# A change to a kernel

A Trainium2 kernel in Tile for eight cores. Each change is traced through the code before it is run; then its result is given, and at the end why.

## The inputs

From the reference program:

~~~python
D_MODEL = 1024
BATCH = 1
SEQ = 512
DEPTH = 1
SB_HEADS = 8
SB_HEAD_DIM = 64
SB_BLOCK = 128
DN_HEADS = 4
DN_KEY_DIM = 128
DN_VALUE_DIM = 128
DN_CONV = 4
DN_CHUNK = 64
D_FF = 2816
N_MOD = 9
EPS = 1e-6
SB_W = SB_HEADS * SB_HEAD_DIM
DN_QK_W = DN_HEADS * DN_KEY_DIM
DN_V_W = DN_HEADS * DN_VALUE_DIM
IN_SPLITS = (SB_W, SB_W, SB_W, DN_QK_W, DN_QK_W, DN_V_W, DN_V_W, DN_HEADS, DN_HEADS, D_MODEL, D_MODEL)
IN_WIDTH = 3 * SB_W + 2 * DN_QK_W + 2 * DN_V_W + 2 * DN_HEADS + 2 * D_MODEL
kernel_name = "hybrid_stickbreak_gdn_macaron_adaln"
_drawn_inputs = setup_float32
def setup_float32(seed: int = 0) -> dict:
    key = jax.random.key(0)
    ks = jax.random.split(key, 24)
    nrm = lambda k, shape, fan_in: jax.random.normal(k, shape, jnp.float32) * (fan_in ** -0.5)
    gain = lambda k, shape: 1.0 + 0.02 * jax.random.normal(k, shape, jnp.float32)
    dt = jnp.exp(jax.random.uniform(ks[14], (DEPTH, DN_HEADS), jnp.float32, np.log(1e-3), np.log(1e-1)))
    return {
        "x": jax.random.normal(ks[0], (BATCH, SEQ, D_MODEL), jnp.float32),
        "c": jax.random.normal(ks[1], (BATCH, D_MODEL), jnp.float32),
        "w_ada": nrm(ks[2], (DEPTH, D_MODEL, N_MOD * D_MODEL), D_MODEL),
        "b_ada": 0.02 * jax.random.normal(ks[3], (DEPTH, N_MOD * D_MODEL), jnp.float32),
        "g_ffn1": gain(ks[4], (DEPTH, D_MODEL)),
        "w_ffn1_in": nrm(ks[5], (DEPTH, D_MODEL, 2 * D_FF), D_MODEL),
        "w_ffn1_out": nrm(ks[6], (DEPTH, D_FF, D_MODEL), D_FF),
        "g_mix": gain(ks[7], (DEPTH, D_MODEL)),
        "w_in": nrm(ks[8], (DEPTH, D_MODEL, IN_WIDTH), D_MODEL),
        "g_q_sb": gain(ks[9], (DEPTH, SB_HEAD_DIM)),
        "g_k_sb": gain(ks[10], (DEPTH, SB_HEAD_DIM)),
        "w_conv": nrm(ks[11], (DEPTH, DN_CONV, 2 * DN_QK_W + DN_V_W), DN_CONV),
        "a_log": jnp.log(jax.random.uniform(ks[12], (DEPTH, DN_HEADS), jnp.float32, 1.0, 16.0)),
        "dt_bias": dt + jnp.log(-jnp.expm1(-dt)),
        "g_dn_out": gain(ks[13], (DEPTH, DN_VALUE_DIM)),
        "w_up_sb": nrm(ks[15], (DEPTH, SB_W, D_MODEL), SB_W),
        "w_up_dn": nrm(ks[16], (DEPTH, DN_V_W, D_MODEL), DN_V_W),
        "w_out": nrm(ks[17], (DEPTH, D_MODEL, D_MODEL), D_MODEL),
        "g_ffn2": gain(ks[18], (DEPTH, D_MODEL)),
        "w_ffn2_in": nrm(ks[19], (DEPTH, D_MODEL, 2 * D_FF), D_MODEL),
        "w_ffn2_out": nrm(ks[20], (DEPTH, D_FF, D_MODEL), D_FF),
    }
def setup_float32(seed=0):
    import zlib
    import numpy as np
    out = dict(_drawn_inputs(seed))
    spreads = {}
    factors = {'g_ffn1': 6.603,
     'g_mix': 5.443,
     'g_q_sb': 32.003,
     'g_k_sb': 32.314,
     'g_dn_out': 24.198,
     'g_ffn2': 21.437}
    for name, (base, spread) in spreads.items():
        noise = np.random.default_rng([zlib.crc32(name.encode()), seed]).standard_normal(out[name].shape)
        drawn = base * np.exp(spread * noise) if base else spread * noise
        out[name] = __import__('jax').numpy.asarray(drawn.astype(out[name].dtype))
    for name, factor in factors.items():
        out[name] = (out[name] * factor).astype(out[name].dtype)
    return out
def setup_inputs():
    return {k: jnp.asarray(v).astype(jnp.bfloat16) for k, v in setup_float32(0).items()}
~~~

## The kernel

This version passes the check below. Parts that the changes do not touch are left out, as marked.

~~~python
import numpy as np
import ml_dtypes
import concourse.bass as bass
import concourse.tile as tile
from concourse import mybir
bf = mybir.dt.bfloat16
f32 = mybir.dt.float32
AF = mybir.ActivationFunctionType
ALU = mybir.AluOpType
ACT_E = mybir.EngineType.Activation
SP_E = mybir.EngineType.SP
G8 = [list(range(8))]
EPS = 1e-6
GP = [(0, 2), (2, 4), (4, 8)]
FK = [(0, 128), (128, 128), (256, 96)]
def input_shard_spec():
    ax = ("core_a", "core_b", "hbm")
    return {
        "w_ffn1_out": (None, ax, None),
        "w_ada": (None, ax, None),
        "c": (None, ax),
    }
BANKS = dict(
    pma=[0], pmb=[4], tp=[1, 2, 3, 4], rp=[5], pB=[7], rp2=[4], hp=[4], pab=[0, 5, 6, 1], pa=[2], pb=[3],
    po=[0, 5, 6, 1, 2, 3, 0, 5], pr=[6, 1], pq=[4], pf=[2, 3, 6], wps=[5], wpt=[1],
    pba=[1], pk0=[0], pk1=[4], pk2=[5], pqk=[7], pvz=[6], pgb=[2], pgc=[1], pc=[3], pss=[1], pkk=[4],
    pD0=[1], pD1=[4], pP=[2, 0], ptk=[7], pkq=[5], ptv=[3], pqn=[3], pks=[7], prr=[6], pvt=[1],
    zp=[7, 5, 0], lp=[5, 7, 0], pY=[2, 1], pM=[4], pE=[2], pS=[3], pO=[3], pf_=[4], pys=[2],
    pus=[6, 0], pud=[4, 2], pw=[7, 3], po3=[7, 4, 0], pws=[4, 6])
def _consts():
    i = np.arange(128)
    ident = np.eye(128)
    incl = (i[:, None] <= i[None, :]) * 1.0
    ut = (i[:, None] > i[None, :]) * 1.0
    blk = ((i[:, None] // 64) == (i[None, :] // 64)) * 1.0
    sel = np.zeros((128, 128))
    sel[64 + np.arange(64), np.arange(64)] = 1.0
    nmask = np.where(i[:, None] < i[None, :], 0.0, -1e30)
    lv = []
    for b in (1, 2, 4, 8, 16, 32, 64):
        jb, ib = i[:, None] // b, i[None, :] // b
        lv.append(-1.0 * ((jb % 2 == 0) & (ib == jb + 1)))
    arr = np.concatenate([ident, incl, ut, blk, sel, nmask] + lv + [ident] * 4 + [-ident], axis=1)
    return arr.astype(ml_dtypes.bfloat16), incl.astype(np.float32)
def kernel(tc, ins, outs):
    nc = tc.nc
    V, S, P, T = nc.vector, nc.scalar, nc.gpsimd, nc.tensor
    out = outs[0]
    cb_np, cf_np = _consts()
    cb_d = nc.inline_tensor(cb_np, name="cst_b")
    cf_d = nc.inline_tensor(cf_np, name="cst_f")
    with tc.sbuf_pool(name="sb", bufs=1) as pool, tc.psum_pool(name="ps", bufs=1) as pp, \
            tc.manual_schedule(engines={ACT_E, SP_E, mybir.EngineType.PE, mybir.EngineType.DVE}):
        def st(shape, dt, name, tag=None):
            return pool.tile(shape, dt, name=name, tag=tag or name)
        uses = {}
        def ps(shape, dt, name):
            seq = BANKS[name]
            uses[name] = uses.get(name, -1) + 1
            return pp.tile(shape, dt, name=name, tag="b%d" % seq[uses[name] % len(seq)])
        def mm(o, l, r, a, z, skip=False):
            T.matmul(o, lhsT=l, rhs=r, start=a, stop=z, skip_group_check=skip)
        def keep_warm(rhs, n, name="wps"):
            wps = ps([128, 512], f32, name)
            for _ in range(n):
                mm(wps[:, 0:rhs.shape[1]], rhs[:, 0:128], rhs, True, True)
        def after(load, trig):
            tc.add_manual_dep(load.ins, trig.ins.name,
                              mybir.DependencyInfo(mybir.DependencyClass.Sync, mybir.DependencyReason.DATA),
                              reason="load yields the DMA queues to the exchange")
        D = nc.sync.dma_start
        S.preload_act_table_set("natural_log_exp_and_others")
        ccol = st([128, 1], bf, "ccol")
        D(out=ccol[:], in_=ins["c"].rearrange("o p -> p o"))
        wa = st([128, 9216], bf, "wa", "t_wa")
        D(out=wa[:, 0:2048], in_=ins["w_ada"][0][:, 0:2048])
        cb = st([128, cb_np.shape[1]], bf, "cb")
        ident = cb[:, 0:128]
        m_incl, m_ut, m_blk, m_sel, m_neg = (cb[:, 128 * k:128 * k + 128] for k in range(1, 6))
        lvm = [cb[:, 768 + 128 * k:896 + 128 * k] for k in range(7)]
        ident4 = cb[:, 768 + 896:768 + 896 + 512]
        nident = cb[:, 2176:2304]
        xt = st([128, 4, 1024], bf, "xt", "t_xt")
        xsrc = ins["x"][0].rearrange("(b p) d -> p b d", p=128)
        S.dma_start(out=cb[:, 0:128], in_=cb_d[:, 0:128])
        D(out=xt[:, 0], in_=xsrc[:, 0])
        S.dma_start(out=xt[:, 1], in_=xsrc[:, 1])
        D(out=xt[:, 2], in_=xsrc[:, 2])
        S.dma_start(out=xt[:, 3], in_=xsrc[:, 3])
        rows = st([96, 128], bf, "rows")
        rows2 = st([14, 128], bf, "rows2")
        for k, n in enumerate(("g_ffn1", "g_mix", "g_ffn2")):
            D(out=rows[8 * k:8 * k + 8], in_=ins[n][0].rearrange("(k p) -> k p", p=128))
        D(out=rows[24:96], in_=ins["b_ada"][0].rearrange("(k p) -> k p", p=128))
        pid = nc.sync.partition_id()
        h = pid // 2
        par = pid % 2
        oth = (1 - par) * 64
        w1 = st([128, 8, 2, 352], bf, "w1", "t_w")
        w1s = ins["w_ffn1_in"][0].rearrange("(k p) n -> p k n", p=128)
        w1o = st([128, 3, 1024], bf, "w1o", "t_wo")
        nhalf = st([128, 4], f32, "nhalf")
        phalf = st([128, 4], f32, "phalf")
        ones = st([128, 128], bf, "ones")
        onesf = st([128, 128], f32, "onesf")
        epst = st([128, 1], f32, "epst")
        one1 = st([128, 1], f32, "one1")
        epf = st([128, 1], f32, "epf")
        V.memset(ones[:], 1.0)
        V.memset(epst[:], EPS)
        V.memset(one1[:], 1.0)
        V.memset(onesf[:], 1.0)
        P.memset(phalf[:], 0.5)
        P.memset(epf[:], 16.0 * 128.0 * EPS * EPS)
        zeros = st([128, 512], bf, "zeros")
        P.memset(zeros[:], 0.0)
        cs = st([128, 4], f32, "cs")
        chl = st([128, 2], bf, "chl")
        S.activation(cs[:, 0:1], ccol[:], AF.Exp, scale=-1.0)
        V.tensor_scalar(cs[:, 1:2], cs[:, 0:1], 1.0, None, op0=ALU.add)
        V.reciprocal(cs[:, 2:3], cs[:, 1:2])
        V.tensor_tensor(cs[:, 3:4], cs[:, 2:3], ccol[:], op=ALU.mult)
        V.tensor_copy(chl[:, 0:1], cs[:, 3:4])
        V.tensor_tensor(chl[:, 1:2], cs[:, 3:4], chl[:, 0:1], op=ALU.subtract)
        def ada(b0, b1, name):
            nb = b1 - b0
            pm = ps([128, nb, 2], f32, "pm" + name)
            for b in range(nb):
                mm(pm[:, b], wa[:, 128 * (b0 + b):128 * (b0 + b) + 128], chl[:], True, True)
            mine = st([128, nb], f32, "mm" + name)
            V.tensor_reduce(mine[:], pm[:], axis=mybir.AxisListType.X, op=ALU.add)
            every = st([128, 8, nb], f32, "me" + name)
            with tc.collective(replica_groups=G8, shared_outs=[every[:]], sems=1) as cc:
                inc = cc.remote_dma_broadcast_einops(every[:], mine[:], remote_sem=cc.sems[0],
                                                     repeat="R p f -> S p R f")
                cc.wait_inc(cc.sems[0], inc, acquire=[every[:]])
                trig = cc.last_trigger
            return every, trig
        def ada_sum(every, nb, name):
            red = st([128, nb], f32, "mr" + name)
            V.tensor_reduce(red[:], every[:].rearrange("p r b -> p b r"), axis=mybir.AxisListType.X, op=ALU.add)
            return red
        ev0, trig_a = ada(0, 16, "a")
        for q in range(4):
            for ab in (0, 1):
                dl = D(out=w1[:, 2 * q:2 * q + 2, ab],
                       in_=w1s[:, 2 * q:2 * q + 2, bass.ds(pid * 352 + 2816 * ab, 352)])
                if q == 0 and ab == 0:
                    after(dl, trig_a)
        D(out=w1o[:, 0:2], in_=ins["w_ffn1_out"][0][0:256].rearrange("(k p) n -> p k n", p=128))
        D(out=w1o[0:96, 2], in_=ins["w_ffn1_out"][0][256:352])
        D(out=wa[:, 2048:9216], in_=ins["w_ada"][0][:, 2048:9216])
        D(out=cb[:, 128:], in_=cb_d[:, 128:])
        cvs = ins["w_conv"][0]
        D(out=rows2[0:4], in_=cvs[:, bass.ds(h * 128 + 512, 128)])
        D(out=rows2[4:8], in_=cvs[:, bass.ds(h * 128, 128)])
        D(out=rows2[8:12, 0:64], in_=cvs[:, bass.ds(h * 128 + oth + 1024, 64)])
        D(out=rows2[8:12, 64:128], in_=cvs[:, bass.ds(pid * 64 + 1024, 64)])
        D(out=rows2[12:13, 0:64], in_=ins["g_q_sb"][:, :])
        D(out=rows2[12:13, 64:128], in_=ins["g_k_sb"][:, :])
        D(out=rows2[13:14, 0:64], in_=ins["g_dn_out"][0:1, bass.ds(oth, 64)])
        D(out=rows2[13:14, 64:128], in_=ins["g_dn_out"][0:1, bass.ds(par * 64, 64)])
        xo = st([64, 1024], bf, "xo")
        D(out=xo[:], in_=ins["x"][0][bass.ds(pid * 64, 64), :])
        cf = st([128, 128], f32, "cf")
        D(out=cf[:], in_=cf_d[:, :])
        al = st([128, 2], bf, "al")
        D(out=al[:, 0:1], in_=ins["a_log"][0:1, bass.ds(h, 1)].partition_broadcast(128))
        D(out=al[:, 1:2], in_=ins["dt_bias"][0:1, bass.ds(h, 1)].partition_broadcast(128))
        wsrc = ins["w_in"][0].rearrange("(k p) n -> p k n", p=128)
        wkq = st([128, 8, 3, 128], bf, "wkq")
        wvz = st([128, 8, 128], bf, "wvz")
        wba = st([128, 8, 2], bf, "wba")
        wqk = st([128, 8, 128], bf, "wqk")
        wr = st([128, 8, 2, 128], bf, "wr")
        D(out=wba[:, :, 0:1], in_=wsrc[:, :, bass.ds(h + 3584, 1)])
        D(out=wba[:, :, 1:2], in_=wsrc[:, :, bass.ds(h + 3588, 1)])
        D(out=wkq[:, :, 0], in_=wsrc[:, :, bass.ds(h * 128 + 2048, 128)])
        D(out=wkq[:, :, 1], in_=wsrc[:, :, bass.ds(h * 128 + 1536, 128)])
        ss = st([128, 8], f32, "ss")
        V.memset(ss[:], 0.0)
        junk = st([128, 2, 1024], bf, "junk", "t_part0")
        rx = st([128, 4], f32, "rx")
        rB = st([128, 512], f32, "rB")
        def sqv(b, o, n, col):
            V.scalar_tensor_tensor(junk[:, 1, o:o + n], xt[:, b, o:o + n], 1.0, xt[:, b, o:o + n],
                                   op0=ALU.mult, op1=ALU.mult, accum_out=ss[:, col:col + 1])
        def gains(red, b0, jsh, jsc, gofs, name):
            g = st([128, 8], f32, "g" + name)
            t = st([128, 16], f32, "gt_" + name)
            V.tensor_tensor(t[:, 0:8], red[:, 8 * jsc - b0:8 * jsc - b0 + 8], vecs[:, 24 + 8 * jsc:32 + 8 * jsc], op=ALU.add)
            V.scalar_tensor_tensor(g[:], t[:, 0:8], 1.0, vecs[:, gofs:gofs + 8], op0=ALU.add, op1=ALU.mult)
            V.tensor_tensor(t[:, 8:16], red[:, 8 * jsh - b0:8 * jsh - b0 + 8], vecs[:, 24 + 8 * jsh:32 + 8 * jsh], op=ALU.add)
            return g, t[:, 8:16]
        S.activation(junk[:, 0], xt[:, 0], AF.Square, accum_out=ss[:, 0:1])
        sqv(1, 0, 1024, 1)
        sqv(3, 0, 1024, 3)
        S.activation(junk[:, 0, 0:512], xt[:, 2, 0:512], AF.Square, accum_out=ss[:, 2:3])
        sqv(2, 512, 512, 4)
        V.tensor_tensor(ss[:, 2:3], ss[:, 2:3], ss[:, 4:5], op=ALU.add)
        rp = ps([128, 128], bf, "rp")
        tps = []
        for j in range(4):
            tp = ps([128, 2, 512], bf, "tp")
            tps.append(tp)
        for b in (1, 0, 3, 2):
            for k in range(8):
                T.transpose(tps[k // 2][:, k % 2, 128 * b:128 * b + 128], xt[:, b, 128 * k:128 * k + 128], ident)
            if b == 3:
                T.transpose(rp[:, 0:96], rows[0:96, :], ident[0:96, 0:96])
        vecs = st([128, 128], f32, "vecs")
# ... lines 212 to 217 left out
        def scale_x(k):
            if k % 2:
                S.activation(u1[:, k], tps[k // 2][:, k % 2], AF.Copy, scale=g1[:, k:k + 1])
            else:
                V.tensor_scalar(u1[:, k], tps[k // 2][:, k % 2], g1[:, k:k + 1], None, op0=ALU.mult)
        def split(v, name):
            t = st([128, 8, 2], bf, name)
            V.tensor_copy(t[:, :, 0], v)
            V.tensor_tensor(t[:, :, 1], v, t[:, :, 0], op=ALU.subtract)
            return t
        def shift_mm(w, sh, name):
            o = st([128, 3, 2], f32, name)
            pws = ps([128, 3, 2, 2], f32, "pws")
            for m, (c, wd) in enumerate(FK):
                for ab in (0, 1):
                    for k in range(8):
                        mm(pws[0:wd, m, ab], w[:, k, ab, c:c + wd], sh[:, k], k == 0, k == 7, True)
            V.tensor_reduce(o[:, 0:2], pws[:, 0:2], axis=mybir.AxisListType.X, op=ALU.add)
            V.tensor_reduce(o[0:96, 2], pws[0:96, 2], axis=mybir.AxisListType.X, op=ALU.add)
            return o
# ... lines 238 to 250 left out
        def rb1():
            pB = ps([128, 512], f32, "pB")
            for i in (0, 1):
                mm(pB[:], ones[:], dgx[:, i].rearrange("p b t -> p (b t)"), i == 0, i == 1)
            S.copy(rB[:, 0:256], pB[:, 0:256])
            V.tensor_copy(rB[:, 256:512], pB[:, 256:512])
            S.preload_act_table_set("silu_and_others")
# ... lines 258 to 260 left out
            def act(m, w, pa, pb):
                t = st([128, 2, 512], f32, "tg%d" % m, "t_part%d" % (m % 2))
                V.tensor_tensor(t[0:w, 0], pa[0:w], rB[0:w], op=ALU.mult)
                S.activation(sil[0:w, m], t[0:w, 0], AF.Silu, bias=ws1[0:w, m, 0:1])
                V.tensor_tensor(t[0:w, 1], pb[0:w], rB[0:w], op=ALU.mult)
                V.scalar_tensor_tensor(hid[0:w, m], t[0:w, 1], ws1[0:w, m, 1:2], sil[0:w, m],
                                       op0=ALU.add, op1=ALU.mult)
# ... lines 268 to 286 left out
            for grp in ((0, 1, 2, 3), (4, 5, 6, 7)):
                i = grp[0] // 4
                pos = [ps([128, 512], f32, "po") for _ in grp]
                for n in grp:
                    for k in (0, 1):
                        mm(pos[n % 4][:], wout[:, k, 128 * n:128 * n + 128], hid[:, k], k == 0, False)
                for n in grp:
                    mm(pos[n % 4][:], wout[0:96, 2, 128 * n:128 * n + 128], hid[0:96, 2], False, True)
                    src = pos[n % 4][:].rearrange("p (s t) -> p s t", s=8)
                    if n % 2 and gate is not None:
                        V.tensor_scalar(parts[i][:, :, n % 4], src, gate[:, n:n + 1], None, op0=ALU.mult)
                    elif n % 2:
                        V.tensor_copy(parts[i][:, :, n % 4], src)
                    else:
                        S.activation(parts[i][:, :, n % 4], src, AF.Copy,
                                     scale=1.0 if gate is None else gate[:, n:n + 1])
                    if n == 7 and late is not None:
                        late()
                if i == 0 and mid is not None:
                    mid()
            trigs = []
            with tc.collective(replica_groups=G8, shared_outs=[r[:] for r in recvs], sems=2) as cc:
                for i in (0, 1):
                    inc = cc.remote_dma_broadcast_einops(
                        recvs[i][:].rearrange("p r n t -> p r (n t)"), parts[i][:].rearrange("p r n t -> p r (n t)"),
                        remote_sem=cc.sems[i], rearrange="R p S f -> S p R f")
                    cc.wait_inc(cc.sems[i], inc, acquire=[recvs[i][:]])
                    trigs.append(cc.last_trigger)
            return recvs, trigs
        def bcn(ap, n=4):
            return ap.unsqueeze(2).to_broadcast([128, n, 64])
        def rsum(i, recvs, gate, hprev, hn):
            pr = ps([128, 4, 64], f32, "pr")
            for r in range(8):
                mm(pr[:], ident, recvs[i][:, r], r == 0, r == 7)
            if gate is None:
                V.tensor_tensor(hn[:, 4 * i:4 * i + 4], pr[:], hprev[:, 4 * i:4 * i + 4], op=ALU.add)
                return
            t = st([128, 4, 64], f32, "rt" + hn.name, "t_rt%d" % i)
            V.tensor_tensor(t[:], pr[:], bcn(gate[:, 4 * i:4 * i + 4]), op=ALU.mult)
            V.tensor_tensor(hn[:, 4 * i:4 * i + 4], t[:], hprev[:, 4 * i:4 * i + 4], op=ALU.add)
        def norm_gather(hn, g, s, name, produce):
            sq = st([128, 8, 64], bf, "sq" + name, "t_sq")
            hg = st([128, 8, 64], f32, "hg" + name, "t_hg")
            pq = ps([128, 64], f32, "pq")
            for i in (0, 1):
                produce(i)
                sl = slice(4 * i, 4 * i + 4)
                S.activation(sq[:, sl], hn[:, sl], AF.Square)
                P.tensor_tensor(hg[:, sl], hn[:, sl], bcn(g[:, sl]), op=ALU.mult)
            for k in range(8):
                mm(pq[:], ones[:], sq[:, k], k == 0, k == 7)
            keep_warm(sq[:].rearrange("p n t -> p (n t)"), 7)
            rb = st([128, 64], f32, "rb" + name, "t_rb")
            S.activation(rb[:], pq[:], AF.Ln, scale=1.0 / 1024, bias=epst[:])
            S.activation(rb[:], rb[:], AF.Exp, scale=-0.5)
            un, ug, uk = gather_tiles(name)
            for i, (a, b) in enumerate(GP):
                V.tensor_tensor(hg[:, a:b], hg[:, a:b], rb[:].unsqueeze(1).to_broadcast([128, b - a, 64]), op=ALU.mult)
                V.tensor_tensor(un[i][:], hg[:, a:b], bcn(s[:, a:b], b - a), op=ALU.add)
            keep_warm(un[2][:].rearrange("p n t -> p (n t)"), 1)
            return uk, gather(un, ug)
        def gather_tiles(name):
            un = [st([128, b - a, 64], bf, "un%d%s" % (i, name), "t_un%d" % i) for i, (a, b) in enumerate(GP)]
            ug = [st([128, 8, b - a, 64], bf, "ug%d%s" % (i, name), "t_ug%d" % i) for i, (a, b) in enumerate(GP)]
            def uk(k):
                i = 0 if k < 2 else 1 if k < 4 else 2
                return ug[i][:, :, k - GP[i][0]]
            return un, ug, uk
        def gather(un, ug):
            with tc.collective(replica_groups=G8, shared_outs=[t[:] for t in ug], sems=len(ug)) as cc:
                for i in range(len(ug)):
                    inc = cc.remote_dma_broadcast_einops(
                        ug[i][:].rearrange("p r n t -> p r (n t)"), un[i][:].rearrange("p n t -> p (n t)"),
                        remote_sem=cc.sems[i], repeat="R p f -> S p R f")
                    cc.wait_inc(cc.sems[i], inc, acquire=[ug[i][:]])
                return cc.last_trigger
        h0 = st([128, 8, 64], f32, "h0")
        md = {}
        def gate_half(j):
            g = st([128, 8], f32, "gt%d" % j)
            V.tensor_tensor(g[:], md["r1"][:, 8 * j - 16:8 * j - 8], vecs[:, 24 + 8 * j:32 + 8 * j], op=ALU.add)
            V.tensor_scalar(g[:], g[:], 0.5, None, op0=ALU.mult)
            return g
        def late1():
            md["r1"] = ada_sum(md["ev"], 56, "b")
            md["gt1"] = gate_half(2)
            md["2"] = gains(md["r1"], 16, 3, 4, 8, "2")
        def mid1():
            md["ev"] = ada(16, 72, "b")[0]
        rc1, trg1 = ffn(lambda k: u1[:, k], w1, w1o, "1", mid=mid1, late=late1)
        dl = D(out=wkq[:, :, 2, 0:64], in_=wsrc[:, :, bass.ds(h * 128 + oth + 2560, 64)])
        after(dl, trg1[0])
        D(out=wkq[:, :, 2, 64:128], in_=wsrc[:, :, bass.ds(pid * 64 + 2560, 64)])
        dl = D(out=wvz[:, :, 0:64], in_=wsrc[:, :, bass.ds(pid * 64 + 1024, 64)])
        after(dl, trg1[1])
        D(out=wvz[:, :, 64:128], in_=wsrc[:, :, bass.ds(pid * 64 + 3072, 64)])
        D(out=wqk[:, :, 0:64], in_=wsrc[:, :, bass.ds(pid * 64, 64)])
        D(out=wqk[:, :, 64:128], in_=wsrc[:, :, bass.ds(pid * 64 + 512, 64)])
        rp2 = ps([128, 128], bf, "rp2")
        T.transpose(rp2[:, 0:14], rows2[0:14, :], ident[0:14, 0:14])
        S.copy(vecs[:, 96:110], rp2[:, 0:14])
        hp = ps([128, 8, 64], bf, "hp")
        for k in range(8):
            T.transpose(hp[:, k], xo[:, 128 * k:128 * k + 128], ident[0:64, 0:64])
        S.copy(h0[:], hp[:])
        dg = st([128, 12, 128], bf, "dg")
        for k in range(12):
            S.activation(dg[:, k], ident, AF.Copy, scale=vecs[:, 96 + k:97 + k])
        pads = []
        for i in range(3):
            pd = st([128, 515], bf, "pad%d" % i)
            P.memset(pd[:, 0:3], 0.0)
            pads.append(pd)
        Pz = st([128, 6, 4, 128], bf, "Pz")
        P.memset(Pz[:], 0.0)
        h1 = st([128, 8, 64], f32, "h1")
        def prod1(i):
            rsum(i, rc1, md["gt1"], h0, h1)
            if i == 0:
                keep_warm(rc1[0][:].rearrange("p r n t -> p (r n t)")[:, 0:512], 3)
        u2, trg2 = norm_gather(h1, md["2"][0], md["2"][1], "u2", prod1)
        gqk = st([128, 1], f32, "gqk")
        V.tensor_copy(gqk[:], vecs[:, 108:109])
        V.tensor_scalar(gqk[0:64], vecs[0:64, 108:109], 0.125, None, op0=ALU.mult)
        gdn = st([128, 1], f32, "gdn")
        V.tensor_copy(gdn[:], vecs[:, 109:110])
        nea = st([128, 2], f32, "nea")
        V.tensor_copy(nea[:, 1:2], al[:, 1:2])
        S.activation(nea[:, 0:1], al[:, 0:1], AF.Exp)
        V.tensor_scalar(nea[:, 0:1], nea[:, 0:1], -1.0, None, op0=ALU.mult)
        gt2, gt3 = gate_half(5), gate_half(8)
        md["3"] = gains(md["r1"], 16, 6, 7, 16, "3")
        s3h = split(md["3"][1], "s3h")
        gg3 = st([128, 8], f32, "gg3")
        V.tensor_tensor(gg3[:], gt2[:], md["3"][0][:], op=ALU.mult)
        dl = D(out=wr[:, :, 0], in_=wsrc[:, :, bass.ds(pid * 128 + 3592, 128)])
        after(dl, trg2)
        D(out=wr[:, :, 1], in_=wsrc[:, :, bass.ds(pid * 128 + 4616, 128)])
        wup = st([128, 8, 1024], bf, "wup", "t_wa")
        D(out=wup[0:64], in_=ins["w_up_sb"][0].rearrange("(r p) n -> p r n", p=64))
        D(out=wup[64:128], in_=ins["w_up_dn"][0].rearrange("(r p) n -> p r n", p=64))
        wo = st([128, 8, 1024], bf, "wo", "t_wout")
        D(out=wo[:], in_=ins["w_out"][0].rearrange("(k p) n -> p k n", p=128))
        w2 = st([128, 8, 2, 352], bf, "w2", "t_w")
        w2s = ins["w_ffn2_in"][0].rearrange("(k p) n -> p k n", p=128)
        w2os = ins["w_ffn2_out"][0].rearrange("(r q) n -> q r n", r=8)
        w2o = {}
        def w2_load(name, tag, m, a, b):
            t = st([128, b - a, 1024], bf, name, tag)
            o, w = FK[m]
            for r in range(a, b):
                w2o[m, r] = t[0:w, r - a]
            return D(out=t[0:w], in_=w2os[o:o + w, a:b])
        for ab in (0, 1):
            D(out=w2[:, :, ab], in_=w2s[:, :, bass.ds(pid * 352 + 2816 * ab, 352)])
        def p3(t):
            return t.rearrange("p (r t) -> p r t", r=8)
        def c4(t):
            return t.rearrange("p (c t) -> p c t", c=4)
        def bc(a):
            return a.unsqueeze(2).to_broadcast([128, 4, 128])
        def stream(p, w):
            for k in range(8):
                mm(p3(p[:]), w[:, k], u2(k), k == 0, k == 7)
                yield
        def draw(it, n):
            for _ in range(n):
                next(it, None)
        kqv = st([128, 3, 512], bf, "kqv")
        kqs = st([128, 2, 512], bf, "kqs")
        pba = ps([128, 4, 2], f32, "pba")
        pkqv = [ps([128, 512], f32, "pk%d" % i) for i in range(3)]
        pvz = ps([128, 512], f32, "pvz")
        sk, sq_, sv = (stream(pkqv[i], wkq[:, :, i]) for i in range(3))
        svz = stream(pvz, wvz)
        def ba_part(ks):
            for tb in range(4):
                for q in (0, 1):
                    for k in ks:
                        mm(pba[64 * q:64 * q + 64, tb], u2(k)[:, 2 * tb + q], wba[:, k], False, k == 7, True)
        mm(pba[:].rearrange("p a b -> p (a b)"), zeros[:, 0:128], zeros[:, 0:8], True, False, True)
        for a, b in GP:
            ba_part(range(a, b))
            draw(sk, b - a)
            draw(sq_, b - a)
        aa = st([128, 4], f32, "aa")
        ab_ = st([128, 4], f32, "ab_")
        beta = st([128, 4], f32, "beta")
        gg = st([128, 4], f32, "gg")
        ggb = st([128, 4, 128], f32, "ggb", "t_ggb")
        V.tensor_scalar(aa[:], pba[:, :, 1], nea[:, 1:2], None, op0=ALU.add)
        S.activation(ab_[:], aa[:], AF.Abs)
        S.activation(ab_[:], ab_[:], AF.Exp, scale=-1.0)
        S.activation(ab_[:], ab_[:], AF.Ln, bias=one1[:])
        S.activation(beta[:], pba[:, :, 0], AF.Exp, scale=-1.0)
        S.preload_act_table_set("exp_and_others")
        V.tensor_copy(pads[0][:, 3:515], pkqv[0][:])
        V.scalar_tensor_tensor(gg[:], aa[:], 0.0, ab_[:], op0=ALU.max, op1=ALU.add)
        V.tensor_scalar(gg[:], gg[:], nea[:, 0:1], None, op0=ALU.mult)
        V.tensor_copy(ggb[:], bc(gg[:]))
        V.tensor_scalar(beta[:], beta[:], 1.0, None, op0=ALU.add)
        V.reciprocal(beta[:], beta[:])
        gc = st([128, 4], f32, "gc")
        egc = st([128, 4], f32, "egc")
        da = st([128, 4, 128], f32, "da")
        mx = st([128, 4096], bf, "mx", "t_xt")
        E_ = c4(mx[:, 0:512])
        ETS = c4(mx[:, 512:1024])
        LT = c4(mx[:, 1024:1536])
        AT = c4(mx[:, 1536:2048])
        RH = mx[:, 2048:3072].rearrange("p (c a t) -> p c a t", c=4, a=2)
        Y = mx[:, 3072:4096].rearrange("p (c a t) -> p c a t", c=4, a=2)
        egB = st([128, 4, 128], bf, "egB")
        egl = st([128, 4], f32, "egl")
        def conv_mm(i):
            pc = ps([128, 512], f32, "pc")
            def go():
                for j in range(4):
                    mm(pc[:], dg[:, 4 * i + j], pads[i][:, j:j + 512], j == 0, j == 3)
                    yield
            return pc, go()
        def conv_post(i, pc):
            th_ = st([128, 512], f32, "thc%d" % i, "t_thc%d" % (i % 2))
            S.activation(th_[:], pc[:], AF.Tanh, scale=0.5)
            return lambda: V.scalar_tensor_tensor(kqv[:, i], th_[:], 1.0, pc[:], op0=ALU.add, op1=ALU.mult)
        pc0, cv0 = conv_mm(0)
        draw(cv0, 4)
        pgc = ps([128, 4], f32, "pgc")
        mm(pgc[:], cf[:], gg[:], True, True)
        pgb = ps([128, 4, 128], f32, "pgb")
        for c in range(4):
            mm(pgb[:, c], ggb[:, c], cf[:], True, True)
        draw(sv, 4)
        S.copy(pads[1][:, 3:515], pkqv[1][:])
        conv_post(0, pc0)()
        V.tensor_tensor(kqs[:, 0], kqv[:, 0], kqv[:, 0], op=ALU.mult)
        V.tensor_copy(gc[:], pgc[:])
        for c in range(4):
            V.tensor_scalar(da[:, c], pgb[:, c], gc[:, c:c + 1], 0.0, op0=ALU.subtract, op1=ALU.min)
        S.activation(E_, da[:], AF.Exp)
        S.activation(egc[:], gc[:], AF.Exp)
        S.activation(egB[:], pgb[:], AF.Exp)
        S.activation(egl[:], pgb[:, :, 127], AF.Exp)
        pkk = ps([128, 4, 128], f32, "pkk")
        for c in range(4):
            kc = kqv[:, 0, 128 * c:128 * c + 128]
            mm(pkk[:, c], kc, kc, True, True)
        pss = ps([128, 4], f32, "pss")
        for c in range(4):
            mm(pss[:, c:c + 1], kqs[:, 0, 128 * c:128 * c + 128], ones[:, 0:1], True, True)
        draw(svz, 5)
        sse = st([128, 4], f32, "sse")
        V.tensor_scalar(sse[:], pss[:], 4.0 * EPS, None, op0=ALU.add)
        Sj = st([128, 4], f32, "Sj")
        V.reciprocal(Sj[:], sse[:])
        V.tensor_tensor(Sj[:], Sj[:], beta[:], op=ALU.mult)
        V.tensor_tensor(ETS, E_, m_incl.unsqueeze(1).to_broadcast([128, 4, 128]), op=ALU.mult)
        Nl = st([128, 7, 4, 128], bf, "Nl", "t_u1")
        for g in (0, 1):
            for c in (2 * g, 2 * g + 1):
                V.scalar_tensor_tensor(LT[:, c], pkk[:, c], Sj[:, c:c + 1], ETS[:, c], op0=ALU.mult, op1=ALU.mult)
            V.tensor_tensor(Nl[:, 0, 2 * g:2 * g + 2], LT[:, 2 * g:2 * g + 2],
                            lvm[0].unsqueeze(1).to_broadcast([128, 2, 128]), op=ALU.mult)
        for l in range(1, 7):
            P.tensor_tensor(Nl[:, l], LT, lvm[l].unsqueeze(1).to_broadcast([128, 4, 128]), op=ALU.mult)
        nk = st([128, 4], f32, "nk")
        P.tensor_tensor(nk[:], sse[:], phalf[:], op=ALU.pow)
        P.tensor_scalar(nk[:], nk[:], 2.0, None, op0=ALU.mult)
        kdf = st([128, 4], f32, "kdf")
        V.tensor_tensor(kdf[:], ETS[:, :, 127], Sj[:], op=ALU.mult)
        pc1, cv1 = conv_mm(1)
        draw(cv1, 4)
        sttq = conv_post(1, pc1)
        ptk = ps([128, 4, 128], bf, "ptk")
        for c in range(4):
            T.transpose(ptk[:, c], kqv[:, 0, 128 * c:128 * c + 128], ident)
        Kd = st([128, 4, 128], bf, "Kd")
        def rhk(c):
            S.activation(RH[:, c, 1], ptk[:, c], AF.Copy, scale=egc[:, c:c + 1])
            S.activation(Kd[:, c], ptk[:, c], AF.Copy, scale=kdf[:, c:c + 1])
        rhk(0)
        draw(sv, 2)
        pD = []
        Dsb = []
        for g in (0, 1):
            d = ps([128, 2, 2, 128], f32, "pD%d" % g)
            mm(d[:].rearrange("p a c t -> p (a c t)"), ident, ident4, True, False, True)
            pD.append(d)
        for g in (0, 1):
            for c in (0, 1):
                mm(pD[g][:, 0, c], Nl[:, 0, 2 * g + c], ident, False, False, True)
                mm(pD[g][:, 1, c], ident, Nl[:, 0, 2 * g + c], False, False, True)
            dsb = st([128, 2, 2, 128], bf, "Dsb%d" % g)
            Dsb.append(dsb)
        V.tensor_copy(Dsb[0][:], pD[0][:])
        S.copy(Dsb[1][:], pD[1][:])
        draw(sv, 2)
        S.copy(pads[2][:, 3:515], pkqv[2][:])
        def halves(ap, l, e):
            return ap.rearrange("p (j e b) -> p j e b", e=2, b=1 << l)[:, :, e]
        def halves2(ap, l, e):
            return ap.rearrange("p c (j e b) -> p c j e b", e=2, b=1 << l)[:, :, :, e]
        pPg = [ps([128, 2, 64], f32, "pP") for _ in (0, 1)]
        def lv_p(g, l):
            for c in (0, 1):
                mm(pPg[g][:, c].rearrange("p (j b) -> p j b", b=1 << l), Nl[:, l, 2 * g + c],
                   halves(Dsb[g][:, 0, c], l, 0), True, True, True)
        def lv_z(g, l):
            V.tensor_copy(halves2(Pz[:, l - 1, 2 * g:2 * g + 2], l, 0),
                          pPg[g][:].rearrange("p c (j b) -> p c j b", b=1 << l))
        def lv_u(g, l):
            pz = Pz[:, l - 1, 2 * g:2 * g + 2]
            for c in (0, 1):
                if l < 6:
                    mm(halves(pD[g][:, 0, c], l, 0), Dsb[g][:, 1, c], halves(pz[:, c], l, 0), False, False, True)
                mm(halves(pD[g][:, 1, c], l, 1), pz[:, c], halves(Dsb[g][:, 1, c], l, 1), False, l == 6, True)
        def lv_c(g, l):
            for a in ((0, 1) if l < 6 else (1,)):
                V.tensor_copy(halves2(Dsb[g][:, a], l, a), halves2(pD[g][:, a], l, a))
        def level(l, fills=()):
            f = list(fills) + [None] * 4
            def fill(i):
                if f[i] is not None:
                    f[i]()
            lv_z(0, l)
            fill(0)
            lv_u(0, l)
            if l > 1:
                lv_c(1, l - 1)
            fill(1)
            lv_p(1, l)
            lv_c(0, l)
            fill(2)
            if l < 6:
                lv_p(0, l + 1)
            lv_z(1, l)
            fill(3)
            lv_u(1, l)
            if l == 6:
                lv_c(1, 6)
        def D_(*its):
            def go():
                for it, n in its:
                    draw(it, n)
            return go
        lv_p(0, 1)
        level(1, [D_((svz, 1)), D_((svz, 2)), sttq])
        for c in range(1, 4):
            rhk(c)
        pqk = ps([128, 512], f32, "pqk")
        sqk = stream(pqk, wqk)
        gz = st([128, 512], f32, "gz")
        S.preload_act_table_set("silu_and_others")
        S.activation(gz[64:128], pvz[64:128], AF.Silu)
        pc2, cv2 = conv_mm(2)
        level(2, [D_((cv2, 1)), D_((cv2, 2)), D_((cv2, 1), (sqk, 1)), D_((sqk, 2))])
        S.activation(kqv[:, 2], pc2[:], AF.Silu)
        S.preload_act_table_set("natural_log_exp_and_others")
        QgT = st([128, 512], bf, "QgT")
        P.tensor_tensor(QgT[:], kqv[:, 1], egB[:].rearrange("p c t -> p (c t)"), op=ALU.mult)
        w2_load("w2o2", "wkq", 1, 0, 3)
        level(3, [D_((sqk, 2)), D_((sqk, 2)), D_((sqk, 1))])
        qks = st([128, 512], bf, "qks")
        S.activation(qks[:], pqk[:], AF.Square)
        vT = st([64, 512], bf, "vT")
        S.copy(vT[:], pvz[0:64])
        pkq = ps([128, 4, 128], f32, "pkq")
        def kq_mm():
            for c in range(4):
                mm(pkq[:, c], kqv[:, 0, 128 * c:128 * c + 128], kqv[:, 1, 128 * c:128 * c + 128], True, True)
        def at():
            for c in range(4):
                S.activation(AT[:, c], pkq[:, c], AF.Copy, scale=Sj[:, c:c + 1])
            P.tensor_tensor(AT, AT, ETS, op=ALU.mult)
        pqn = ps([128, 512], f32, "pqn")
        rqk = st([128, 512], f32, "rqk", "t_ggb")
        def qn_mm():
            mm(pqn[:], m_blk, qks[:], True, True)
            S.activation(rqk[:], pqn[:], AF.Ln, scale=1.0 / 64, bias=epst[:])
            S.activation(rqk[:], rqk[:], AF.Exp, scale=-0.5)
        tv = {}
        def tv_mm():
            ptv = tv["p"] = ps([128, 4, 128], bf, "ptv")
            for c in range(4):
                T.transpose(ptv[:, c], kqv[:, 2, 128 * c:128 * c + 128], ident)
        h1g = st([128, 8, 64], f32, "h1g", "dg")
        P.tensor_tensor(h1g[:], h1[:], bcn(md["3"][0][:], 8), op=ALU.mult)
        level(4, [kq_mm, qn_mm, at, tv_mm])
        for c in range(4):
            S.activation(RH[:, c, 0], tv["p"][:, c], AF.Copy, scale=nk[:, c:c + 1])
        prr = ps([128, 512], f32, "prr")
        sr0 = stream(prr, wr[:, :, 0])
        qkn = st([128, 512], bf, "qkn")
        pks = ps([64, 512], f32, "pks")
        kn = st([64, 512], bf, "kn")
        def ks_mm():
            mm(pks[:], m_sel[:, 0:64], qkn[:], True, True)
            S.copy(kn[:], pks[:])
        banks = [[(3, 0), (1, 128)], [(2, 0)], [(0, 0)]]
        sbt = {}
        sbn = {}
        sbl = {}
        def sb_scores(bi):
            w = sum(512 - 128 * b for b, _ in banks[bi])
            zp = ps([128, w], f32, "zp")
            for b, o in banks[bi]:
                wb = 512 - 128 * b
                mm(zp[:, o:o + wb], kn[:, 128 * b:128 * b + 128], qkn[0:64, 128 * b:512], True, False, True)
                mm(zp[:, o:o + 128], ident, m_neg, False, True, True)
            ls = st([128, w], f32, "ls%d" % bi, "t_ls%d" % bi)
            rp_ = st([128, w], f32, "rp%d" % bi, "t_rp%d" % bi)
            sp_ = st([128, w], bf, "sp%d" % bi)
            nl_ = st([128, w], bf, "nl%d" % bi)
            S.activation(ls[:], zp[:], AF.Abs)
            S.activation(ls[:], ls[:], AF.Exp, scale=-1.0)
            S.activation(ls[:], ls[:], AF.Ln, bias=one1[:])
            if bi < 2:
                S.activation(rp_[:], zp[:], AF.Relu)
                P.tensor_tensor(sp_[:], rp_[:], ls[:], op=ALU.add)
            wt_ = st([128, w], bf, "wT%d" % bi)
            for b, o in banks[bi]:
                sbt[b] = (sp_, nl_, wt_, o)
            sbn[bi] = (sp_, nl_, zp, ls, rp_, wt_)
        def sb_nl(bi):
            sp_, nl_, zp, ls, rp_, _ = sbn[bi]
            if bi == 2:
                V.scalar_tensor_tensor(sp_[:], zp[:], 0.0, ls[:], op0=ALU.max, op1=ALU.add)
            V.scalar_tensor_tensor(nl_[:], zp[:], 0.0, ls[:], op0=ALU.min, op1=ALU.subtract)
        def sb_weights_mm(bi):
            w = sum(512 - 128 * b for b, _ in banks[bi])
            lp = ps([128, w], f32, "lp")
            for b, o in banks[bi]:
                wb = 512 - 128 * b
                sp_, nl_, wt_, _ = sbt[b]
                mm(lp[:, o:o + wb], nident, nl_[:, o:o + wb], True, False, True)
                mm(lp[:, o:o + wb], m_ut, sp_[:, o:o + wb], False, b == 3, True)
                for b2 in range(b + 1, 4):
                    s2_, _, _, o2 = sbt[b2]
                    mm(lp[:, o + 128 * (b2 - b):o + wb], ones[:], s2_[:, o2:o2 + 512 - 128 * b2], False, b2 == 3, True)
            sbl[bi] = lp
        def sb_weights_exp(bi):
            S.activation(sbn[bi][5][:], sbl[bi][:], AF.Exp, scale=-1.0)
        level(5, [D_((sr0, 1)),
                  lambda: (draw(sr0, 1), V.scalar_tensor_tensor(qkn[:], pqk[:], gqk[:, 0:1], rqk[:], op0=ALU.mult, op1=ALU.mult)),
                  lambda: (draw(sr0, 1), ks_mm()), D_((sr0, 1))])
        S.activation(kqs[:, 1], kqv[:, 1], AF.Square, scale=float(np.sqrt(4.0 * 16384.0 * EPS)))
        level(6, [D_((sr0, 1)), lambda: sb_scores(0), D_((sr0, 1)), D_((sr0, 1))])
# ... lines 735 to 738 left out
        for g in (0, 1):
# ... lines 740 to 743 left out
            pYs.append(pY)
        draw(sr0, 8)
        S.copy(rs[:, :, 0], p3(prr[:]))
        sb_scores(2)
        prr = ps([128, 512], f32, "prr")
        sr1 = stream(prr, wr[:, :, 1])
        pM = ps([128, 2, 128], f32, "pM")
        MT = st([128, 2, 128], bf, "MT")
        Sts = [None]
        def y_copy(g, a):
            V.tensor_copy(Y[:, 2 * g:2 * g + 2, a], pYs[g][:, :, a])
        def mt(c):
            mm(pM[:, c - 1], Y[:, c, 1], Kd[:, c], True, True)
            V.scalar_tensor_tensor(MT[:, c - 1], ident, egl[:, c:c + 1], pM[:, c - 1], op0=ALU.mult, op1=ALU.subtract)
        def state(c):
            pS = ps([128, 128], f32, "pS")
            mm(pS[:], Kd[:, c], Y[:, c, 0], True, c == 0)
            if c:
                mm(pS[:], MT[:, c - 1], Sts[c][:], False, True)
            stt = st([128, 128], bf, "St%d" % (c + 1))
            V.tensor_copy(stt[:], pS[:])
            Sts.append(stt)
# ... lines 766 to 778 left out
        state(2)
        draw(sr1, 2)
        pvt = ps([128, 4, 64], bf, "pvt")
        for c in range(4):
# ... lines 783 to 792 left out
        V.tensor_copy(vsb[:], pvt[:])
        draw(sr1, 3)
        sqo = st([128, 512], bf, "sqo")
        S.activation(sqo[:], pOf, AF.Square)
# ... lines 797 to 809 left out
        sb_weights_exp(2)
        draw(sr1, 3)
        S.copy(rs[:, :, 1], p3(prr[:]))
        S.preload_act_table_set("silu_and_others")
        yT = st([128, 512], bf, "yT")
# ... lines 815 to 884 left out
        def act2(m, w, pa, pb):
            t = st([128, 2, 512], f32, "tf%d" % m, "t_part%d" % (m % 2))
            rb_ = rbg[0:w].rearrange("p r t -> p (r t)")
            V.tensor_tensor(t[0:w, 0], pa[0:w], rb_, op=ALU.mult)
            S.activation(sil[0:w, m], t[0:w, 0], AF.Silu, bias=wsb[0:w, m, 0:1])
            V.tensor_tensor(t[0:w, 1], pb[0:w], rb_, op=ALU.mult)
            V.scalar_tensor_tensor(hid[0:w, m], t[0:w, 1], wsb[0:w, m, 1:2], sil[0:w, m], op0=ALU.add, op1=ALU.mult)
        def fin(acc, m, w, ks):
            for k in ks:
                for ab in (0, 1):
                    mm(acc[ab][0:w], w2[:, k, ab, 128 * m:128 * m + w], u3(k), k == 0, k == 7)
# ... lines 896 to 934 left out
        def out_mm(i, a, b, ms):
            p = po3[i]
            for m in ms:
                w = FK[m][1]
                for r in range(8):
                    for n in range(a, b):
                        mm(p[:, n - a], w2o[m, r][:, 128 * n:128 * n + 128], hr[0:w, m, r],
                           False, m == 2 and r == 7, True)
        def finish(i, a, b):
            V.tensor_tensor(h3t[:, a:b], po3[i][:], gt3[:, a:b].unsqueeze(2).to_broadcast([128, b - a, 64]), op=ALU.mult)
            V.tensor_tensor(h3[:, a:b], h3t[:, a:b], h2[:, a:b], op=ALU.add)
        def turn(i, a, b):
            pf = ps([64, b - a, 128], bf, "pf")
            for n in range(a, b):
                T.transpose(pf[:, n - a], h3[:, n], ident)
            S.copy(fos[i][:], pf[:].rearrange("p n d -> p (n d)"))
        out_mm(0, *pieces[0], (0, 1))
        out_mm(1, *pieces[1], (0, 1))
# ... lines 953 to 971 left out
~~~

## The check

Each version is built for the chip and then run in the instruction-level simulator with its race detector on. The run must end, and the outputs must be finite and agree with the reference within bounds. A version can fail by a data race, a semaphore race, a deadlock, NaN or inf, wrong values, a read of memory that it has not written, or a refusal by the build. The simulator fills memory that was never written with NaN and refuses most reads of bytes that still belong to an earlier tile. Tile gives a tile its slot at its first write; tiles of one tag take their slots in the order in which the code first writes them, while other ready work may be reordered; a deadlock over slots is found when the kernel is built.

## Change 1, to the kernel above

~~~diff
--- before.py
+++ after.py
@@ -23,7 +23,7 @@
 BANKS = dict(
     pma=[0], pmb=[4], tp=[1, 2, 3, 4], rp=[5], pB=[7], rp2=[4], hp=[4], pab=[0, 5, 6, 1], pa=[2], pb=[3],
     po=[0, 5, 6, 1, 2, 3, 0, 5], pr=[6, 1], pq=[4], pf=[2, 3, 6], wps=[5], wpt=[1],
-    pba=[1], pk0=[0], pk1=[4], pk2=[5], pqk=[7], pvz=[6], pgb=[2], pgc=[1], pc=[3], pss=[1], pkk=[4],
+    pba=[1], pk0=[0], pk1=[4], pk2=[5], pqk=[7], pvz=[6], pgb=[2], pgc=[1], pc=[3], pss=[1], pkk=[0],
     pD0=[1], pD1=[4], pP=[2, 0], ptk=[7], pkq=[5], ptv=[3], pqn=[3], pks=[7], prr=[6], pvt=[1],
     zp=[7, 5, 0], lp=[5, 7, 0], pY=[2, 1], pM=[4], pE=[2], pS=[3], pO=[3], pf_=[4], pys=[2],
     pus=[6, 0], pud=[4, 2], pw=[7, 3], po3=[7, 4, 0], pws=[4, 6])
@@ -469,7 +469,7 @@
         for a, b in GP:
             ba_part(range(a, b))
             draw(sk, b - a)
-            draw(sq_, b - a)
+        draw(sq_, 4)
         aa = st([128, 4], f32, "aa")
         ab_ = st([128, 4], f32, "ab_")
         beta = st([128, 4], f32, "beta")
@@ -517,8 +517,7 @@
         pgb = ps([128, 4, 128], f32, "pgb")
         for c in range(4):
             mm(pgb[:, c], ggb[:, c], cf[:], True, True)
-        draw(sv, 4)
-        S.copy(pads[1][:, 3:515], pkqv[1][:])
+        draw(sq_, 2)
         conv_post(0, pc0)()
         V.tensor_tensor(kqs[:, 0], kqv[:, 0], kqv[:, 0], op=ALU.mult)
         V.tensor_copy(gc[:], pgc[:])
@@ -535,6 +534,9 @@
         pss = ps([128, 4], f32, "pss")
         for c in range(4):
             mm(pss[:, c:c + 1], kqs[:, 0, 128 * c:128 * c + 128], ones[:, 0:1], True, True)
+        draw(sq_, 2)
+        S.copy(pads[1][:, 3:515], pkqv[1][:])
+        draw(sv, 4)
         draw(svz, 5)
         sse = st([128, 4], f32, "sse")
         V.tensor_scalar(sse[:], pss[:], 4.0 * EPS, None, op0=ALU.add)
~~~

### Trace

1. Hunks in order.
 - BANKS: `pkk=[4]` becomes `pkk=[0]`, so the pkk tile moves from tag b4 to tag b0.
 - GP loop: `draw(sq_, b - a)` leaves the loop. `draw(sq_, 4)` follows it once. This touches pkqv[1] in bank 4.
 - After pgb: `draw(sv, 4)` (bank 5) and `S.copy(pads[1][:, 3:515], pkqv[1][:])` go; `draw(sq_, 2)` comes in.
 - After pss: `draw(sq_, 2)`, the S.copy into pads[1] and `draw(sv, 4)` are placed before `draw(svz, 5)`.

2. Does each stream still issue its eight matmuls before its reader? The generator runs k = 0..7, with start at k==0 and stop at k==7.
 - sk: GP gives b - a = 2, 2, 4, which is 8 and unchanged. Its reader is `V.tensor_copy(pads[0][:, 3:515], pkqv[0][:])`, later in the code.
 - sq_: 4 (k=0..3), then 2 (k=4,5), then 2 (k=6,7), which is 8. The moved S.copy directly follows the last draw, so it reads a closed group.
 - sv: 4, then `draw(sv, 2)` after rhk(0), then `draw(sv, 2)` after the Dsb copies, which is 8 before `S.copy(pads[2]...)`.
 - svz: 5, then 1 and 2 in level 1, which is 8 before `gz` reads pvz.
 All counts close.

3. Is pads[1] filled before its first read? Its readers are the matmuls of `pc1, cv1 = conv_mm(1)` and `draw(cv1, 4)`, which come after kdf, below the moved copy. Columns 0..2 come from the earlier P.memset and 3..514 from the copy. The name and bytes are the same, and Tile draws the read-after-write edge.

4. Bank 0 as a sequence of first writes: po (ffn), then pk0 (pkqv[0], sk k=0), then pkk, then the second pP, then the later zp and lp.
 - pk0 has one reader, the V copy into pads[0]. It stands before conv_mm(0), hence well before the pkk matmuls. The pkk inputs kqv[:, 0] also derive from it through pads[0], pc0 and conv_post(0). Release of pk0 is thus upstream of pkk; no wait points forward.
 - pkk is [128, 4, 128] f32, 2048 bytes per partition, one full bank. It fits.
 - pkk's readers are the four `V.scalar_tensor_tensor(LT[:, c], pkk[:, c], ...)`.
 - `pP=[2, 0]`: use 0 is bank 2, use 1 is bank 0. The latter is pPg[1], first written by lv_p(1, 1) inside level(1), after all LT operations in V's order. Does that wait form a cycle? The LT operations need pkk, Sj and ETS. Sj needs pss and beta, and all their PE producers are issued before level(1). There is no cycle.

5. Bank 4: pq (norm_gather), then pk1, then pD1. Formerly pkk stood between pk1 and pD1.
 - pq is read by the Ln into rb before the gather that u2 depends on, so pk1's first write finds it free.
 - pD1 is first written by the ident4 matmul after rhk(0). pk1's last reader is the moved S.copy, earlier in S's order. It waits only for sq_ k=7, which PE issues before conv_mm(1). The release is reachable.
 - Had pkk stayed in bank 4, it would have waited on a copy written after it, whose remaining matmuls come after it on PE. The table entry now says 0, which closes that question.

6. Could the open pk1 group be damaged? It is open from k=0 to k=7 across conv_mm(0) in bank 3, pgc in bank 1, pgb in bank 2, pkk in bank 0 and pss in bank 1. The Trainium skill's PSUM page confines a first_mm clear to the bank holding the output, over the quadrants written. No other first_mm lands in bank 4 meanwhile. Bank 5's sv group opens later, after wps there is dead, and no tile of bank 5 intervenes before pkq in level 4.

7. In-order queues: can S, V and PE lock one another?
 - PE: conv 0, pgc, pgb, sq_ 4..5, pkk, pss, sq_ 6..7, sv, svz, conv 1.
 - S: Tanh(pc0), E_, egc, egB, egl, copy pads[1], Tanh(pc1).
 - V: stt kqv0, kqs, gc, da, sse, Sj, ETS, LT, kdf.
 PE pkk needs V's stt, which needs S's Tanh, which needs PE conv 0. S's E_ needs V's da, which needs pgb and gc. The copy needs sq_ 7, after pss; pss needs V's kqs. Every edge goes back in code order, so no ring forms. Tanh no longer has the pads[1] copy ahead of it, which only relaxes S.

8. Lifetime of operands read later. wkq's tag is taken by `w2_load("w2o2", "wkq", 1, 0, 3)` after level 2, past the last sq_ and sv draws. The u2 tiles also serve sqk, svz and the later sr streams, so the new sq_ reads are not the last. The moved copy runs under the exp set; the ScalarE page states copy is in every table set.

9. Left-out lines (735 to 743 among them) come after these tiles are finished with; the bank tags order their users. Nothing there decides the changed accesses.

10. Weighing: the riskiest new access is pkk's write into bank 0 after pk0. The V copy into pads[0] closes it, and the LT reads close the handover to pP. The delayed pk1 copy is closed by 4+2+2 = 8 and by standing before conv_mm(1) and pD1. No fault was found; the version is expected to pass.

Verdict before the run: it passes the check (chance of passing: 95 in 100).

### Result

The version passed the check.

## Why change 1 passed

A near version deadlocked:

~~~text
concourse.bass_interp.DeadlockException: Deadlock detected!
Tile h1g_1009 (needed by I-1010, InstTensorTensor from kernel.py::676) is waiting for a slot of tag 'dg' of pool 'sb' (bufs=1); all of that tag's slots are held by dg_564.
Tile pkk_831 (needed by I-832, InstMatmult from kernel.py::62) is waiting for a slot of tag 'b4' of pool 'ps' (bufs=1); all of that tag's slots are held by pk1_701.
Tile w2o2_977 (needed by I-978, InstDMACopy from kernel.py::440) is waiting for a slot of tag 'wkq' of pool 'sb' (bufs=1); all of that tag's slots are held by wkq_199.
If the tiles on a line above must be live at the same time, raise bufs= for their tag or give some of them another tag.
[cut]
~~~

From that version to this one:

~~~diff
--- before.py
+++ after.py
@@ -24,5 +24,5 @@
     pma=[0], pmb=[4], tp=[1, 2, 3, 4], rp=[5], pB=[7], rp2=[4], hp=[4], pab=[0, 5, 6, 1], pa=[2], pb=[3],
     po=[0, 5, 6, 1, 2, 3, 0, 5], pr=[6, 1], pq=[4], pf=[2, 3, 6], wps=[5], wpt=[1],
-    pba=[1], pk0=[0], pk1=[4], pk2=[5], pqk=[7], pvz=[6], pgb=[2], pgc=[1], pc=[3], pss=[1], pkk=[4],
+    pba=[1], pk0=[0], pk1=[4], pk2=[5], pqk=[7], pvz=[6], pgb=[2], pgc=[1], pc=[3], pss=[1], pkk=[0],
     pD0=[1], pD1=[4], pP=[2, 0], ptk=[7], pkq=[5], ptv=[3], pqn=[3], pks=[7], prr=[6], pvt=[1],
     zp=[7, 5, 0], lp=[5, 7, 0], pY=[2, 1], pM=[4], pE=[2], pS=[3], pO=[3], pf_=[4], pys=[2],
~~~

The delayed `sq_` stream was the risk. Its last two matmuls, and so the copy `S.copy(pads[1][:, 3:515], pkqv[1][:])` that last reads pk1, now stand after the pkk and pss matmuls. pk1 sits in bank 4 (`pk1=[4]`), and each bank tag has one slot.

With `pkk=[4]`, pkk's first write would need pk1's slot. That slot is released only after matmuls and a copy which the code places later, on engines kept in written order by `tc.manual_schedule`. That is a ring. The near version, which differs only in this entry, shows it: "Tile pkk_831 ... is waiting for a slot of tag 'b4' ... held by pk1_701". The `dg` and `wkq` lines of the message are likely work stuck behind it.

With `pkk=[0]`, pkk follows pk0. pk0's only reader, `V.tensor_copy(pads[0][:, 3:515], pkqv[0][:])`, stands earlier, and pkk's operand `kqv[:, 0]` descends from that copy. The next bank 0 user, the second `pP`, comes after the `LT` reads. Bank 4 passes from pk1 to pD1, whose first write follows the copy.

The rule comes from the message and the code: a tile's slot must not depend on a release that needs work written behind the tile's first write on its in-order queue.

On a chip. No chip run of this version is shown, and a pass in the simulator leaves that open.

The trace in hindsight. Steps 4 and 5 decided it, and step 5 also named the near version's ring before its message was seen: "it would have waited on a copy written after it". Recounted: `sq_` 4+2+2 = 8, `sv` 4+2+2 = 8, `svz` 5+1+2 = 8, `sk` 2+2+4 = 8; pkk is 4 × 128 × 4 = 2048 bytes.

Step 6 holds as far as the printed code shows: in bank 5 no printed tile but pk2 stands between wps and pkq.

Step 9 is partly false: the left-out lines 212 to 286 stand before these tiles, not after them, and what the left-out lines hold cannot be read here. The pass settles the slot order across them for the build.

To carry over. When a matmul stream's last steps and its evacuating copy are moved later, check every tile first written between the old and new place for the same single-slot PSUM tag, and follow both the vacated and the newly used bank to their next users.
